# A change to a kernel

A Trainium2 kernel in Tile for eight cores. Each change is traced through the code before it is run; then its result is given, and at the end why.

## The inputs

From the reference program:

~~~python
D_MODEL = 1024
BATCH = 1
SEQ = 512
DEPTH = 1
GRID_W = 64
CTX_LEN = 256
NORM_EPS = 1e-6
ROPE_BASE = 10000.0
MASK_VALUE = -1e30
DA_HEADS = 4
DA_HEAD_DIM = 64
Q_BLOCK = 128
WA_HEADS = 8
WA_KV_HEADS = 2
WA_GROUP = WA_HEADS // WA_KV_HEADS
WA_HEAD_DIM = 64
WINDOW = 128
BAND_BLOCK = WINDOW
QA_COLS = DA_HEADS * 2 * DA_HEAD_DIM
KA_COLS = DA_HEADS * 2 * DA_HEAD_DIM
VA_COLS = DA_HEADS * 2 * DA_HEAD_DIM
QB_COLS = WA_HEADS * WA_HEAD_DIM
KB_COLS = WA_KV_HEADS * WA_HEAD_DIM
VB_COLS = WA_KV_HEADS * WA_HEAD_DIM
IN_COLS = QA_COLS + KA_COLS + VA_COLS + QB_COLS + KB_COLS + VB_COLS
SPLIT_POINTS = [QA_COLS, QA_COLS + KA_COLS, QA_COLS + KA_COLS + VA_COLS,
                QA_COLS + KA_COLS + VA_COLS + QB_COLS,
                QA_COLS + KA_COLS + VA_COLS + QB_COLS + KB_COLS]
DA_OUT = DA_HEADS * 2 * DA_HEAD_DIM
WA_OUT = WA_HEADS * WA_HEAD_DIM
MIX_WIDTH = DA_OUT + WA_OUT
N_EXPERTS = 32
TOP_K = 4
D_EXPERT = 1024
SWIGLU_LIMIT = 7.0
def setup_float32(seed: int = 0) -> dict:
    key = jax.random.key(0)
    ks = jax.random.split(key, 24)
    D, L, E, F = D_MODEL, DEPTH, N_EXPERTS, D_EXPERT
    nrm = lambda k, s: jax.random.normal(k, s, jnp.float32)
    return {
        "x": nrm(ks[0], (BATCH, SEQ, D)),
        "c": nrm(ks[1], (BATCH, D)),
        "ctx": nrm(ks[2], (BATCH, CTX_LEN, D)),
        "c_ctx": nrm(ks[3], (D,)),
        "w_mod": nrm(ks[4], (L, D, 6 * D)) * (0.5 * D ** -0.5),
        "b_mod": nrm(ks[5], (L, 6 * D)) * 0.02,
        "norm1_g": 1.0 + 0.05 * nrm(ks[6], (L, D)),
        "w_in": nrm(ks[7], (L, D, IN_COLS)) * D ** -0.5,
        "lam_q1": 0.1 * nrm(ks[8], (L, DA_HEAD_DIM)),
        "lam_k1": 0.1 * nrm(ks[9], (L, DA_HEAD_DIM)),
        "lam_q2": 0.1 * nrm(ks[10], (L, DA_HEAD_DIM)),
        "lam_k2": 0.1 * nrm(ks[11], (L, DA_HEAD_DIM)),
        "subln_g": 1.0 + 0.05 * nrm(ks[12], (L, 2 * DA_HEAD_DIM)),
        "sink": 0.5 * nrm(ks[13], (L, WA_HEADS)),
        "w_out": nrm(ks[14], (L, MIX_WIDTH, D)) * MIX_WIDTH ** -0.5,
        "norm2_g": 1.0 + 0.05 * nrm(ks[15], (L, D)),
        "w_router": nrm(ks[16], (L, D, E)) * D ** -0.5,
        "b_router": 0.01 * nrm(ks[17], (L, E)),
        "w_gate_up": nrm(ks[18], (L, E, D, 2 * F)) * D ** -0.5,
        "b_gate_up": 0.01 * nrm(ks[19], (L, E, 2 * F)),
        "w_down": nrm(ks[20], (L, E, F, D)) * F ** -0.5,
        "b_down": 0.01 * nrm(ks[21], (L, E, D)),
        "final_g": 1.0 + 0.05 * nrm(ks[22], (D,)),
    }
def setup_float32(seed=0):
    import zlib
    import numpy as np
    out = dict(_drawn_inputs(seed))
    spreads = {}
    factors = {'norm1_g': 4.751,
     'lam_q1': 3.79,
     'lam_k1': 26.336,
     'lam_q2': 64.0,
     'subln_g': 4.238,
     'sink': 8.0,
     'b_router': 19.688,
     'b_gate_up': 42.533,
     'b_down': 52.503,
     'lam_k2': 3.713,
     'norm2_g': 2.863}
    for name, (base, spread) in spreads.items():
        noise = np.random.default_rng([zlib.crc32(name.encode()), seed]).standard_normal(out[name].shape)
        drawn = base * np.exp(spread * noise) if base else spread * noise
        out[name] = __import__('jax').numpy.asarray(drawn.astype(out[name].dtype))
    for name, factor in factors.items():
        out[name] = (out[name] * factor).astype(out[name].dtype)
    return out
def setup_inputs():
    return {k: jnp.asarray(v).astype(jnp.bfloat16) for k, v in setup_float32(0).items()}
~~~

## The kernel

This version passes the check below. Parts that the changes do not touch are left out, as marked.

~~~python
import numpy as np
from concourse import mybir
import concourse.bass as bass
BF = mybir.dt.bfloat16
F16 = mybir.dt.float16
F32 = mybir.dt.float32
I32 = mybir.dt.int32
AX = ("core_a", "core_b", "hbm")
ALU = mybir.AluOpType
ACT = mybir.ActivationFunctionType
XAX = mybir.AxisListType.X
G8 = [list(range(8))]
PSUM = bass.MemoryType.PSUM
C = 128
EPS = 1e-6
def input_shard_spec():
    return {
        "w_gate_up": (None, AX, None, None),
        "w_down": (None, AX, None, None),
        "b_gate_up": (None, AX, None),
        "sink": (None, AX),
    }
def _rope_tables():
    nf = 16
    inv = (10000.0 ** (-np.arange(nf, dtype=np.float64) / nf)).astype(np.float32)
# ... lines 26 to 36 left out
def _rot_T():
    R = np.zeros((128, 128), np.float32)
    for m in range(128):
        if m % 32 < 16:
            R[m, m + 16] = -1.0
        else:
            R[m, m - 16] = 1.0
    return R.T.copy()
def kernel(tc, ins, outs):
# ... lines 46 to 58 left out
    V, S, P, T = nc.vector, nc.scalar, nc.gpsimd, nc.tensor
    dma = nc.sync.dma_start
    adma = nc.scalar.dma_start
    with tc.tile_pool(name="const", bufs=1) as cp, tc.tile_pool(name="wts", bufs=2) as wp:
        rowsA = cp.tile([16, 128], BF, name="rowsA")
        rowsM = cp.tile([2, 128], BF, name="rowsM")
        rowsB = cp.tile([30, 128], BF, name="rowsB")
        v8 = lambda t: t.rearrange("a (k p) -> (a k) p", p=128)
        ident_b = cp.tile([128, 128], BF, name="ident_b")
        epsc = cp.tile([128, 1], F32, name="epsc")
        V.memset(epsc[:], EPS)
        dummy = cp.tile([128, 2], F32, name="dummy")
# ... lines 71 to 74 left out
        onef = cp.tile([128, 128], F32, name="onef")
        V.memset(onef[:], 1.0)
        nhalf = cp.tile([128, 8], F32, name="nhalf")
        V.memset(nhalf[:], -0.5)
        ones_h = cp.tile([128, 128], F16, name="ones_h")
        V.memset(ones_h[:], 1.0)
        ones_b = cp.tile([1, 128], BF, name="ones_b")
        V.memset(ones_b[:], 1.0)
        mean_b = cp.tile([128, 2], BF, name="mean_b")
        V.memset(mean_b[:, 0:1], 1.0 / 128)
        V.memset(mean_b[:, 1:2], 1.0 / 1024)
        iota_h = cp.tile([128, 128], F16, name="iota_h")
        P.iota(iota_h[:], [[1, 128]], base=0, channel_multiplier=0, allow_small_or_imprecise_dtypes=True)
        ident_h = cp.tile([128, 128], F16, name="ident_h")
        ident_f = cp.tile([128, 128], F32, name="ident_f")
        cols = cp.tile([128, 48], F32, name="cols")
        sil = cp.tile([128, 16], F16, name="sil")
        mod1 = cp.tile([128, 16, 2], F32, name="mod1")
        mod2 = cp.tile([128, 32], F32, name="mod2")
        lamsink = cp.tile([128, 6], F32, name="lamsink")
        x2T = cp.tile([128, 8, 64], F32, name="x2T")
        ysend = cp.tile([128, 8, 64], F16, name="ysend")
        ysendb = cp.tile([64, 8, 64], F16, name="ysendb")
        yra = cp.tile([128, 8, 64], F16, name="yra")
        yrb = cp.tile([64, 8, 64], F16, name="yrb")
        xTo = cp.tile([128, 8, 64], BF, name="xTo")
        small = cp.tile([1, 4, 64], BF, name="small")
        snk = cp.tile([1, 1], BF, name="snk")
        rt = cp.tile([128, 1280], F16, name="rt")
# ... lines 104 to 107 left out
        cb = cp.tile([128, 256], BF, name="cb")
        ml_b = cb[:, 0:128]
        mr_b = cb[:, 128:256]
        woa = cp.tile([128, 4, 1024], BF, name="woa")
        wob = cp.tile([64, 8, 1024], BF, name="wob")
        wr = cp.tile([128, 8, 32], BF, name="wr")
        brb = cp.tile([1, 32], BF, name="brb")
        bdn = cp.tile([32, 1024], BF, name="bdn")
        bgr = cp.tile([32, 256], BF, name="bgr")
        gb = cp.tile([128, 2, 32], F32, name="gb")
        a2 = cp.tile([128, 8], F32, name="a2")
        wrf = cp.tile([128, 8, 32], F32, name="wrf")
        sln = cp.tile([128, 1], F32, name="sln")
        x1 = cp.tile([128, 8, 64], F32, name="x1")
        crow = cp.tile([64, 32], F32, name="crow")
        wr32 = cp.tile([128, 8, 32], F32, name="wr32")
        brf = cp.tile([1, 32], F32, name="brf")
        sh2 = mod2[:, 8:16]
        ring = {}
        def chunk(gate=None):
            i = len(ring)
            if i >= 48:
                return
            e, c = divmod(i, 12)
            t = wp.tile([128, 2048], BF, name="w", bufs=24)
            ring[i] = t
            if gate is not None:
                P.tensor_copy(t[0:1, 0:1], gate)
            if c < 8:
# ... lines 137 to 141 left out
        with tc.tile_pool(name="ph1", bufs=1) as p1:
            hxT = p1.tile([128, 8, 768], F16, name="hxT")
            wq = p1.tile([128, 8, 128], BF, name="wq")
            wk = p1.tile([128, 8, 128], BF, name="wk")
            wv = p1.tile([128, 8, 192], BF, name="wv")
            wm2 = p1.tile([128, 8, 512], BF, name="wm2")
            xo = p1.tile([64, 1024], BF, name="xo")
            p0c = tc.tile_pool(name="ph0", bufs=1)
            p0 = p0c.__enter__()
            wm1 = p0.tile([128, 8, 256], BF, name="wm1")
            x_sb = p0.tile([128, 6, 1024], BF, name="x_sb")
# ... lines 153 to 159 left out
            with tc.tile_pool(name="ps1", bufs=1, space=PSUM, reuse_waits="tile") as pp:
                V.tensor_copy(ident_h[:], ident_b[:])
                V.tensor_copy(ident_f[:], ident_b[:])
                pr = pp.tile([128, 16], BF, name="pr", tag="s", bufs=2)
                T.transpose(pr[:], rowsA[:, :], ident_b[0:16, 0:16])
                V.tensor_copy(cols[:, 0:16], pr[:])
                et = p0.tile([128, 16], F32, name="et")
# ... lines 167 to 171 left out
                pm = pp.tile([128, 2, 2], F32, name="pm", tag="s", bufs=2)
# ... lines 173 to 175 left out
                prm = pp.tile([128, 2], BF, name="prm", tag="t", bufs=5)
                T.transpose(prm[:], rowsM[:, :], ident_b[0:2, 0:2])
                V.tensor_copy(cols[:, 16:18], prm[:])
                ms1 = p0.tile([128, 2, 2], F32, name="ms1")
# ... lines 180 to 185 left out
                ss = p0.tile([128, 6], F32, name="ss")
                xn = p0.tile([128, 6, 1024], F16, name="xn")
                def sumsq(n, eng):
                    if eng is S:
                        S.activation(xn[:, n, :], x_sb[:, n, :], ACT.Square, accum_out=ss[:, n:n + 1])
                    else:
                        V.scalar_tensor_tensor(xn[:, n, :], x_sb[:, n, :], 1.0, x_sb[:, n, :], ALU.mult, ALU.mult,
                                               accum_out=ss[:, n:n + 1])
                def rstd(n):
                    V.tensor_scalar(ss[:, n:n + 2], ss[:, n:n + 2], 1.0 / 1024, EPS, ALU.mult, ALU.add)
                    P.tensor_tensor(ss[:, n:n + 2], ss[:, n:n + 2], nhalf[:, 0:2], ALU.pow)
                def scale(n, eng):
                    for m, e in zip((n, n + 1), eng):
                        if e is S:
                            S.activation(xn[:, m, :], x_sb[:, m, :], ACT.Copy, scale=ss[:, m:m + 1])
                        else:
                            V.tensor_scalar(xn[:, m, :], x_sb[:, m, :], ss[:, m:m + 1], None, ALU.mult)
                warm = pp.tile([128, 512], F32, name="warm", tag="w", bufs=1)
                def warmup(src, n):
                    for _ in range(n):
                        T.matmul(warm[:], ident_b[:], src, start=True, stop=True)
# ... lines 207 to 243 left out
                prb = pp.tile([128, 30], BF, name="prb", tag="s", bufs=2)
# ... lines 245 to 247 left out
                amod = p0.tile([128, 8, 2], F32, name="amod")
# ... lines 249 to 253 left out
                for k in range(8):
                    pt = pp.tile([128, 4, 128], F16, name="pt", tag="t", bufs=5)
# ... lines 256 to 262 left out
                for k in range(8):
                    pt = pp.tile([128, 2, 128], F16, name="ptc", tag="t", bufs=5)
# ... lines 265 to 272 left out
            pAc = tc.tile_pool(name="phA", bufs=1, reuse_waits="tile")
            pA = pAc.__enter__()
            q16 = pA.tile([128, 512], F16, name="q16")
            k16 = pA.tile([128, 512], F16, name="k16")
            qrA = pA.tile([128, 512], F16, name="qrA")
            qrB = pA.tile([128, 512], F16, name="qrB")
            P.memset(qrA[64:128, :], 0.0)
            P.memset(qrB[0:64, :], 0.0)
            v16 = pA.tile([128, 6, 192], F16, name="v16")
            kr = pA.tile([128, 768], F16, name="kr")
            nm = pA.tile([128, 8], F32, name="nm")
            sm = pA.tile([128, 8], F32, name="sm")
            with tc.tile_pool(name="ps2", bufs=1, space=PSUM, reuse_waits="tile") as pp:
                def rope(dst, src, tag):
                    rp = pp.tile([128, 512], F32, name="rp", tag=tag, bufs=1)
                    T.matmul(rp[:], rotT_h, src, start=True, stop=True)
                    t1 = pA.tile([128, 512], F32, name="t1", bufs=2)
                    t2 = pA.tile([128, 512], F32, name="t2", bufs=2)
                    P.tensor_tensor(t1[:], src, cos_h, ALU.mult)
                    V.tensor_tensor(t2[:], rp[:], sin_h, ALU.mult)
                    for d_, rs in dst:
                        V.tensor_tensor(d_[rs, :], t1[rs, :], t2[rs, :], ALU.add)
                def vproj(n):
                    pv = pp.tile([128, 512], F32, name="pv", tag="tp", bufs=2)[:, 0:384]
                    for u in range(2):
                        for k in range(8):
                            T.matmul(pv[:, u * 192:(u + 1) * 192], hxT[:, k, (n + u) * 128:(n + u + 1) * 128], wv[:, k, :],
                                     start=k == 0, stop=k == 7)
                    S.copy(v16[:, n:n + 2, :], pv.rearrange("p (u f) -> p u f", u=2))
                ps = pp.tile([128, 512], F32, name="psk", tag="tp", bufs=2)
# ... lines 303 to 305 left out
                ps = pp.tile([128, 512], F32, name="psq", tag="tp", bufs=2)
# ... lines 307 to 311 left out
                ps = pp.tile([128, 512], F32, name="psc", tag="tp", bufs=2)
# ... lines 313 to 320 left out
                ops_ = pp.tile([128, 512], F32, name="o", tag="o", bufs=1)
                def scores(i):
                    n = i % 4
                    st = pp.tile([128, 1024], F32, name="st", tag="s2", bufs=2)
# ... lines 325 to 340 left out
                def soft(i, st):
                    sc, nk, tiles = st
                    V.tensor_reduce(nm[:, i:i + 1], sc, XAX, ALU.max, negate=True)
                    Pm = pA.tile([128, 768], F16, name="Pm", bufs=3)
                    S.activation(Pm[:, 0:nk], sc, ACT.Exp, bias=nm[:, i:i + 1], accum_out=sm[:, i:i + 1])
                    return Pm, tiles
                def turn(i, st):
                    Pm, tiles = st
                    V.reciprocal(sm[:, i:i + 1], sm[:, i:i + 1])
                    dg = pA.tile([128, 128], F16, name="dg", bufs=3)
                    V.tensor_scalar(dg[:], ident_h[:], sm[:, i:i + 1], None, ALU.mult)
                    nt = len(tiles)
                    pT = pA.tile([128, 6, 128], F16, name="pT", bufs=3)
                    for g0 in range(0, nt, 4):
                        ge = min(nt, g0 + 4)
                        tp = pp.tile([128, 4, 128], F32, name="tp", tag="tp", bufs=2)
# ... lines 357 to 362 left out
                    return pT, tiles
                def values(i, st):
                    pT, tiles = st
                    n = i % 4
                    ops, dst, vsl = (ops_[0:64, :], ysendb, slice(128, 192)) if i < 4 else (ops_, ysend, slice(0, 128))
                    for t, kt in enumerate(tiles):
                        T.matmul(ops[:, n * 128:(n + 1) * 128], v16[:, kt, vsl], pT[:, t, :], start=t == 0, stop=t == len(tiles) - 1)
                    V.tensor_copy(dst[:, 2 * n:2 * n + 2, :].rearrange("p s t -> p (s t)"), ops[:, n * 128:(n + 1) * 128])
                def modulation2(j):
                    if j == 0:
                        prb = pp.tile([128, 30], BF, name="prb2", tag="m", bufs=1)
                        T.transpose(prb[:], rowsB[:, :], ident_b[0:30, 0:30])
                        V.tensor_copy(cols[:, 26:48], prb[:, 8:30])
                        md["p"] = pp.tile([128, 4], F32, name="pm2", tag="m", bufs=1)
                        md["s"] = pA.tile([128, 4], F32, name="ms2")
# ... lines 378 to 380 left out
                    if j < 3:
                        return
                    V.tensor_tensor(ms2[:], pm2[:], cols[:, 42:46], ALU.add)
                    with tc.collective(replica_groups=G8, shared_outs=[mod2[:]], sems=1) as cc:
                        inc = cc.remote_dma_broadcast_einops(
# ... lines 386 to 388 left out
                def extras():
                    po = pp.tile([128, 8, 64], BF, name="po", tag="m", bufs=1)
# ... lines 391 to 393 left out
                    lt = pA.tile([1, 2, 64], F32, name="lt")
                    sv = small[:].rearrange("o (a b) d -> o a b d", b=2)
                    V.tensor_tensor(lt[:], sv[:, :, 0, :], sv[:, :, 1, :], ALU.mult)
                    l2 = pA.tile([1, 2], F32, name="l2")
                    V.tensor_reduce(l2[:], lt[:], XAX, ALU.add)
                    S.activation(l2[:], l2[:], ACT.Exp)
                    ls = pA.tile([1, 6], F32, name="ls")
                    P.memset(ls[:], 0.0)
                    nl = pA.tile([1, 2], F32, name="nl")
                    V.tensor_tensor(nl[:, 0:1], l2[:, 1:2], l2[:, 0:1], ALU.subtract)
                    V.tensor_scalar(nl[:, 0:1], nl[:, 0:1], -0.2, None, ALU.add)
                    V.tensor_scalar(nl[:, 1:2], nl[:, 0:1], -1.0, None, ALU.mult)
                    V.tensor_tensor(nl[:, 1:2], nl[:, 1:2], nl[:, 0:1], ALU.max)
# ... lines 407 to 411 left out
                    pl = pp.tile([128, 6], F32, name="pl", tag="m", bufs=1)
                    T.matmul(pl[:], onef[0:1, :], ls[:], start=True, stop=True)
                    V.tensor_copy(lamsink[:], pl[:])
                    V.tensor_scalar(sln[:], cols[:, 46:47], 0.8, None, ALU.mult)
                    P.tensor_copy(wr32[:], wr[:])
                    P.tensor_copy(brf[:], brb[:])
                    pb = pp.tile([128, 2, 32], BF, name="pbias", tag="m", bufs=1)
                    T.transpose(pb[:, 0, :], bgr[:, 0:256:2], ident_b[0:32, 0:32])
                    T.transpose(pb[:, 1, :], bgr[:, 1:256:2], ident_b[0:32, 0:32])
                    V.tensor_copy(gb[:, 0, :], pb[:, 0, :])
                    V.tensor_scalar(gb[:, 1, :], pb[:, 1, :], 1.0, None, ALU.add)
                sts, exs, tts = {}, {}, {}
                sts[0] = scores(0)
                sts[1] = scores(1)
                vproj(4)
                for i in range(10):
# ... lines 428 to 441 left out
                    if i == 5:
# ... lines 443 to 445 left out
                        for _ in range(2):
                            chunk(yrb[0:1, 0, 0:1])
                with tc.collective(replica_groups=G8, shared_outs=[yra[:]], sems=1) as cc:
                    inc2 = cc.remote_dma_broadcast_einops(yra[:], ysend[:], remote_sem=cc.sems[0], rearrange="R p S f -> S p R f")
                    cc.wait_inc(cc.sems[0], inc2, acquire=[yra[:]])
                px = pp.tile([128, 8, 64], F32, name="px", tag="m", bufs=1)
                for k in range(8):
                    for h in range(8):
                        T.matmul(px[:, k, :], wob[:, h, k * 128:(k + 1) * 128], yrb[:, h, :], start=h == 0, stop=h == 7)
                for k in range(8):
                    S.activation(x1[:, k, :], px[:, k, :], ACT.Copy, scale=mod2[:, k:k + 1])
            pAc.__exit__(None, None, None)
        p3c = tc.tile_pool(name="ph3", bufs=1)
        p3 = p3c.__enter__()
        hx2all = p3.tile([128, 4, 1024], F16, name="hx2all")
        gall = p3.tile([128, 4, 4], F32, name="gall")
        frecv = p3.tile([128, 8, 4, 128], F16, name="frecv")
        gT = p3.tile([32, 64], F16, name="gT")
        fgd = p3.tile([128, 8, 128], BF, name="fgd")
        fgr = p3.tile([8, 128], BF, name="fgr")
        fgc = p3.tile([128, 8], F32, name="fgc")
        for _ in range(6):
            chunk(yra[0:1, 0, 0:1])
        with tc.tile_pool(name="ph2", bufs=1) as p2, tc.tile_pool(name="ps4", bufs=1, space=PSUM, reuse_waits="tile") as pp:
            pd = pp.tile([128, 2], F32, name="pd", tag="a", bufs=2)
            px2 = [pp.tile([128, 4, 64], F32, name="px2a", tag="b", bufs=1)]
            pcr = pp.tile([64, 32], F32, name="pcr", tag="l", bufs=1)
            px2.append(pp.tile([128, 4, 64], F32, name="px2b", tag="b2", bufs=1))
            warm = pp.tile([128, 512], F32, name="warm3", tag="w", bufs=1)
            shw = p2.tile([128, 8, 64], F32, name="shw")
            S.copy(shw[0:1, 0, 0:1], yra[0:1, 0, 0:1])
            S.copy(shw[:], sh2.unsqueeze(2).to_broadcast([128, 8, 64]))
            yv = yra[:].rearrange("p (h c) t -> p h c t", c=2)
            d1 = p2.tile([128, 4, 64], F32, name="d1")
            V.tensor_scalar(d1[:], yv[:, :, 1, :], lamsink[:, 1:2], None, ALU.mult)
            d = p2.tile([128, 4, 64], F32, name="d")
            V.scalar_tensor_tensor(d[:], yv[:, :, 0, :], lamsink[:, 0:1], d1[:], ALU.mult, ALU.add)
            dsq = p2.tile([128, 4, 64], BF, name="dsq")
            V.tensor_tensor(dsq[:], d[:], d[:], ALU.mult)
            for c in range(2):
                T.matmul(pd[:, c:c + 1], dsq[:, 2 * c:2 * c + 2, :].rearrange("p h t -> p (h t)"), mean_b[:, 0:1], start=True, stop=True)
            for k in range(8):
                T.matmul(pcr[:], shw[:, k, :], wr32[:, k, :], start=k == 0, stop=False)
            T.matmul(pcr[:], onef[0:1, 0:64], brf[:], start=False, stop=True)
            S.copy(crow[:], pcr[:])
            for _ in range(3):
                T.matmul(warm[:, 0:256], ident_b[:], dsq[:].rearrange("p h t -> p (h t)"), start=True, stop=True)
            rd = p2.tile([128, 2], F32, name="rd")
            V.tensor_scalar(rd[:], pd[:], lamsink[:, 4:5], 1e-36, ALU.add, ALU.max)
            P.tensor_tensor(rd[:], rd[:], nhalf[:, 0:2], ALU.pow)
            dgr = p2.tile([128, 2, 128], F32, name="dgr")
            V.tensor_scalar(dgr[:, 0, :], ident_f[:], rd[:, 0:1], None, ALU.mult)
            S.activation(dgr[:, 1, :], ident_f[:], ACT.Copy, scale=rd[:, 1:2])
            prd = pp.tile([128, 256], F32, name="prd", tag="a", bufs=2)
            T.matmul(prd[:], onef[:], dgr[:].rearrange("p c j -> p (c j)"), start=True, stop=True)
            ya = p2.tile([128, 4, 64], F16, name="ya")
            V.scalar_tensor_tensor(ya[:].rearrange("p h t -> p (h t)"), d[:].rearrange("p h t -> p (h t)"), sln[:], prd[:],
                                   ALU.mult, ALU.mult)
            x1b = p2.tile([128, 8, 64], F32, name="x1b")
            V.tensor_copy(x1b[0:1, 0, 0:1], ya[0:1, 0, 0:1])
            V.tensor_tensor(x1b[:], x1[:], xTo[:], ALU.add)
            V.tensor_scalar(a2[:], mod2[:, 16:24], 1.0, None, ALU.add)
            V.tensor_tensor(a2[:], a2[:], cols[:, 26:34], ALU.mult)
            V.tensor_tensor(wrf[:], wr32[:], a2[:].unsqueeze(2).to_broadcast([128, 8, 32]), ALU.mult)
            xsq = p2.tile([128, 8, 64], BF, name="xsq")
            for k in range(8):
                for h in range(4):
                    T.matmul(px2[k // 4][:, k % 4, :], woa[:, h, k * 128:(k + 1) * 128], ya[:, h, :], start=h == 0, stop=h == 3)
            pvr = pp.tile([64, 1], F32, name="pvr", tag="a", bufs=2)
            plg = pp.tile([64, 32], F32, name="plog", tag="l", bufs=1)
            ptrs = []
            for hh in range(2):
                ks = slice(hh * 4, hh * 4 + 4)
                V.tensor_tensor(x2T[:, ks, :], px2[hh][:], mod2[:, hh * 4:hh * 4 + 4].unsqueeze(2).to_broadcast([128, 4, 64]), ALU.mult)
                V.tensor_tensor(x2T[:, ks, :], x2T[:, ks, :], x1b[:, ks, :], ALU.add)
                S.activation(xsq[:, ks, :], x2T[:, ks, :], ACT.Square)
            for hh in range(2):
                for k in range(hh * 4, hh * 4 + 4):
                    T.matmul(pvr[:], xsq[:, k, :], mean_b[:, 1:2], start=k == 0, stop=k == 7)
                ptr = pp.tile([64, 512], F32, name="ptr", tag="c", bufs=2)
# ... lines 526 to 528 left out
            for k in range(8):
                T.matmul(plg[:], x2T[:, k, :], wrf[:, k, :], start=k == 0, stop=k == 7)
            r2 = p2.tile([64, 1], F32, name="r2")
            V.tensor_scalar(r2[:], pvr[:], EPS, None, ALU.add)
            P.tensor_tensor(r2[:], r2[:], nhalf[0:64, 0:1], ALU.pow)
            hx2t = p2.tile([64, 1024], F16, name="hx2t")
            S.activation(hx2t[:, 0:512], ptrs[0][:], ACT.Copy, scale=r2[:])
            S.activation(hx2t[:, 512:1024], ptrs[1][:], ACT.Copy, scale=r2[:])
            lg = p2.tile([64, 32], F32, name="lg")
            V.scalar_tensor_tensor(lg[:], plg[:], r2[:], crow[:], ALU.mult, ALU.add)
            m8 = p2.tile([64, 8], F32, name="m8")
            V.max(m8[:], lg[:])
            sel = p2.tile([64, 32], F32, name="sel")
            V.tensor_scalar(sel[:], lg[:], m8[:, 3:4], None, ALU.is_ge)
            nmx = p2.tile([64, 1], F32, name="nmx")
            V.tensor_scalar(nmx[:], m8[:, 0:1], -1.0, None, ALU.mult)
            ex = p2.tile([64, 32], F32, name="ex")
            S.activation(ex[:], lg[:], ACT.Exp, bias=nmx[:])
            S.activation(dummy[0:64, 1:2], ex[:, 0:1], ACT.Sigmoid)
            gs = p2.tile([64, 1], F32, name="gs")
            ex2 = p2.tile([64, 32], F32, name="ex2")
            V.scalar_tensor_tensor(ex2[:], ex[:], 1.0, sel[:], ALU.mult, ALU.mult, accum_out=gs[:])
            V.reciprocal(gs[:], gs[:])
            gsend = p2.tile([64, 32], F32, name="gsend")
# ... lines 553 to 563 left out
            pgt = pp.tile([32, 64], F32, name="pgt", tag="a", bufs=2)
            T.transpose(pgt[:], gsend[:], ident_f[0:64, 0:64])
            V.tensor_copy(gT[:], pgt[:])
            wrm = p2.tile([128, 512], BF, name="wrm")
            V.memset(wrm[:], 0.0)
            for src, n in ((sel, 4), (gsend, 2)):
                V.tensor_copy(wrm[0:1, 0:1], src[0:1, 0:1])
                for _ in range(n):
                    T.matmul(warm[:], ident_b[:], wrm[:], start=True, stop=True)
        P.tensor_copy(fgr[0:1, 0:1], gall[0:1, 0, 0:1])
        dma(out=fgr[:], in_=ins["final_g"][:].rearrange("(k p) -> k p", p=128))
        while len(ring) < 24:
            chunk(gall[0:1, 0, 0:1])
        sel4 = p3.tile([128, 4, 4], F16, name="sel4")
        V.tensor_scalar(sel4[:], gall[:], 0.0, None, ALU.is_gt)
        g16 = p3.tile([128, 4, 4], F16, name="g16")
        V.tensor_copy(g16[:], gall[:])
        pos = p3.tile([128, 4, 4], F32, name="pos")
        cnt = p3.tile([128, 4], F32, name="cnt")
        off = p3.tile([128, 4, 4], F32, name="off")
        with tc.tile_pool(name="ps5", bufs=1, space=PSUM) as pp:
            pc = pp.tile([128, 16], F32, name="pc")
            T.matmul(pc[:], tri_h, sel4[:].rearrange("p q e -> p (q e)"), start=True, stop=False)
            for q in range(3):
                T.matmul(pc[:, 4 * q + 4:16].rearrange("p (q e) -> p q e", e=4), ones_h[:],
                         sel4[:, q:q + 1, :].to_broadcast([128, 3 - q, 4]), start=False, stop=q == 2)
            V.tensor_scalar(off[:], sel4[:], -4096.0, 4096.0, ALU.mult, ALU.add)
            V.tensor_tensor(pos[:].rearrange("p q e -> p (q e)"), pc[:], off[:].rearrange("p q e -> p (q e)"), ALU.add)
        pMc = tc.tile_pool(name="phM", bufs=1, reuse_waits="tile")
        pM = pMc.__enter__()
        fsend = [pM.tile([128, 8, 128], F16, name=f"fsend{i}") for i in range(4)]
        def prep(pp, e):
            Sm = pM.tile([128, 4, C], F16, name="Sm", bufs=2)
            for q in range(4):
                V.tensor_scalar(Sm[:, q, :], iota_h[:, 0:C], pos[:, q, e:e + 1], None, ALU.is_equal)
            XT = pM.tile([128, 8, C], F16, name="XT", bufs=2)
            for hh in range(2):
                px = pp.tile([128, 4, C], F32, name="pxt", tag="x", bufs=2)
                for k in range(4):
                    kk = hh * 4 + k
                    for q in range(4):
                        T.matmul(px[:, k, :], hx2all[:, q, kk * 128:(kk + 1) * 128], Sm[:, q, :], start=q == 0, stop=q == 3)
                for k in range(4):
                    kk = hh * 4 + k
                    if k % 2:
                        V.tensor_scalar(XT[:, kk, :], px[:, k, :], a2[:, kk:kk + 1], sh2[:, kk:kk + 1], ALU.mult, ALU.add)
                    else:
                        S.activation(XT[:, kk, :], px[:, k, :], ACT.Identity, bias=sh2[:, kk:kk + 1], scale=a2[:, kk:kk + 1])
            return Sm, XT
        def prep2(pp, e, Sm):
            pg = pp.tile([C, 512], F16, name="pg", tag="y", bufs=3)
            for q in range(4):
                T.transpose(pg[:, q * 128:(q + 1) * 128], Sm[:, q, :], ident_h[:])
            Ge = pM.tile([C, 512], F16, name="Ge", bufs=5)
            S.copy(Ge[:].rearrange("s (r q t) -> s q r t", r=8, q=4),
                   pg[:].rearrange("s (q r t) -> s q r t", q=4, r=8))
            pgs = pp.tile([C, 1], F32, name="pgs", tag="y", bufs=3)
            for q in range(4):
                T.matmul(pgs[:], Sm[:, q, :], g16[:, q, e:e + 1], start=q == 0, stop=q == 3)
            gsl = pM.tile([C, 1], F32, name="gsl", bufs=2)
            V.tensor_copy(gsl[:], pgs[:])
            return Ge, gsl
        def gate_up_j(pp, wt, XT, b0, b1, dst):
            wv_ = wt[:].rearrange("p (k f) -> p k f", k=8)
            ph = pp.tile([128, 2, C], F32, name="ph", tag="h", bufs=3)
            for u in range(2):
                for k in range(8):
                    T.matmul(ph[:, u, :], wv_[:, k, u:256:2], XT[:, k, :], start=k == 0, stop=k == 7)
            g = pM.tile([128, C], F32, name="g", bufs=3)
            sg = pM.tile([128, C], F32, name="sg", bufs=3)
            ln = pM.tile([128, C], F32, name="ln", bufs=3)
            V.tensor_scalar(g[:], ph[:, 0, :], b0, 7.0, ALU.add, ALU.min)
            S.activation(sg[:], g[:], ACT.Sigmoid, scale=1.702)
            V.tensor_scalar(ln[:], ph[:, 1, :], b1, -6.0, ALU.add, ALU.max)
            P.tensor_tensor(g[:], g[:], sg[:], ALU.mult)
            V.scalar_tensor_tensor(dst, ln[:], 8.0, g[:], ALU.min, ALU.mult)
        def down(pp, wts, aT, gsl, nxt):
            ye = pM.tile([C, 1024], F16, name="ye", bufs=5)
            pys = [pp.tile([C, 512], F32, name=f"py{hh}", tag="y", bufs=3) for hh in range(2)]
            for j in range(8):
                wd = wts(j // 2)[:].rearrange("p (k f) -> p k f", k=2)
                for hh in range(2):
                    T.matmul(pys[hh][:], aT[:, j, :], wd[:, j % 2, hh * 512:(hh + 1) * 512], start=j == 0, stop=j == 7)
                if j % 2:
                    nxt()
            for hh in range(2):
                S.activation(ye[:, hh * 512:(hh + 1) * 512], pys[hh][:], ACT.Copy, scale=gsl[:])
            return ye
        def scatter(pp, res, ks=range(8), tag="y"):
            n = len(res)
            pfs = {}
            for k in ks:
                pfs[k] = pp.tile([128, 512], F32, name="pf", tag=tag, bufs=3)
                for i, (Ge, ye) in enumerate(res[:-1]):
                    T.matmul(pfs[k][:], ye[:, k * 128:(k + 1) * 128], Ge[:], start=i == 0, stop=False)
            Ge, ye = res[-1]
            for k in ks:
                T.matmul(pfs[k][:], ye[:, k * 128:(k + 1) * 128], Ge[:], start=n == 1, stop=True)
                dst = fsend[k // 2][:, :, (k % 2) * 64:(k % 2) * 64 + 64]
                V.tensor_tensor(dst, pfs[k][:].rearrange("p (s t) -> p s t", s=8), dst, ALU.add)
        res = []
        with tc.tile_pool(name="ps6", bufs=1, space=PSUM, reuse_waits="tile") as pp:
            Sm, XT = prep(pp, 0)
            pcn = pp.tile([128, 4], F32, name="pcn", tag="y", bufs=3)
            for q in range(4):
                T.matmul(pcn[:], ones_h[:], sel4[:, q, :], start=q == 0, stop=q == 3)
            V.tensor_copy(cnt[:], pcn[:])
            nb = p3.tile([128, 5], F32, name="nb")
            nbi = p3.tile([128, 5], I32, name="nbi")
            gt = p3.tile([128, 4], F32, name="gt")
            V.tensor_reduce(nb[:, 4:5], cnt[:], XAX, ALU.max)
            V.tensor_scalar(nb[:, 0:4], cnt[:], float(C), None, ALU.is_gt)
            for i in range(2, (511 // C) + 1):
                V.tensor_scalar(gt[:], cnt[:], float(C * i), None, ALU.is_gt)
                V.tensor_tensor(nb[:, 0:4], nb[:, 0:4], gt[:], ALU.add)
            V.tensor_copy(nbi[:], nb[:])
            for e in range(4):
                aT = pM.tile([128, 8, C], F16, name="aT", bufs=2)
                for j in range(8):
                    gate_up_j(pp, ring[e * 12 + j], XT, gb[:, 0, e * 8 + j:e * 8 + j + 1], gb[:, 1, e * 8 + j:e * 8 + j + 1], aT[:, j, :])
                    chunk()
                Sm0 = Sm
                if e < 3:
                    Sm, XT = prep(pp, e + 1)
                Ge, gsl = prep2(pp, e, Sm0)
                if e == 1:
                    for i in range(4):
                        V.tensor_copy(fsend[i][0:1, 0, 0:1], aT[0:1, 0, 0:1])
                        V.memset(fsend[i][:], 0.0)
                    pfg = pp.tile([128, 8], BF, name="pfg", tag="y", bufs=3)
                    T.transpose(pfg[:], fgr[:], ident_b[0:8, 0:8])
# ... lines 695 to 697 left out
                if e == 3:
                    rv = nc.values_load(nbi[0:1, 4:5], min_val=0, max_val=512)
                    with tc.If(rv > C):
                        with tc.For_i(0, 4, 1) as ev:
                            n_e = nc.values_load(nbi[0:1, 0:1], min_val=0, max_val=511 // C)
                            with tc.For_i(0, n_e, 1):
                                V.tensor_scalar(pos[:, :, 0:1], pos[:, :, 0:1], -float(C), None, ALU.add)
                                Smf, XTf = prep(pp, 0)
                                Gef, gslf = prep2(pp, 0, Smf)
                                aTf = pM.tile([128, 8, C], F16, name="aT", bufs=2)
                                wgu = ins["w_gate_up"][0].rearrange("e (k p) f -> p e k f", p=128)
                                with tc.For_i(0, 8, 1) as jv:
                                    wt = pM.tile([128, 2048], BF, name="fw", bufs=1)
                                    dma(out=wt[:].rearrange("p (o k f) -> p o k f", o=1, k=8),
                                        in_=wgu[:, bass.ds(ev, 1), :, bass.ds(jv * 256, 256)])
                                    bj = pM.tile([128, 2, 1], F32, name="bj", bufs=1)
                                    V.tensor_copy(bj[:], gb[:, :, bass.ds(jv, 1)])
                                    gate_up_j(pp, wt, XTf, bj[:, 0, :], bj[:, 1, :], aTf[:, bass.ds(jv, 1), :].rearrange("p o t -> p (o t)"))
                                wdn = ins["w_down"][0].rearrange("e (k p) f -> p e k f", p=128)
                                def dnw(i):
                                    if i not in got:
                                        wt = pM.tile([128, 2048], BF, name="fw", bufs=1)
                                        dma(out=wt[:].rearrange("p (o k f) -> p o k f", o=1, k=2),
                                            in_=wdn[:, bass.ds(ev, 1), 2 * i:2 * i + 2, :])
                                        got[i] = wt
                                    return got[i]
                                got = {}
                                one = [(Gef, down(pp, dnw, aTf, gslf, lambda: None))]
                                for k in range(8):
                                    scatter(pp, one, [k])
                            rot = pM.tile([128, 64], F32, name="rot", bufs=1)
# ... lines 729 to 735 left out
                            rotb = pM.tile([128, 2, 32], F32, name="rotb", bufs=1)
                            V.tensor_copy(rotb[:], gb[:])
                            V.tensor_copy(gb[:, :, 0:24], rotb[:, :, 8:32])
                res.append((Ge, down(pp, lambda i: ring[e * 12 + 8 + i], aT, gsl, chunk)))
            scatter(pp, res, range(3), "h")
            for k in range(3, 8):
                scatter(pp, res, [k], "h")
            with tc.collective(replica_groups=G8, shared_outs=[frecv[:]], sems=4) as cc:
                incs = [cc.remote_dma_broadcast_einops(frecv[:, :, i, :], fsend[i][:], remote_sem=cc.sems[i],
                                                       rearrange="R p S f -> S p R f") for i in range(4)]
                for i in range(4):
                    cc.wait_inc(cc.sems[i], incs[i], acquire=[frecv[:, :, i, :]])
        pMc.__exit__(None, None, None)
        with tc.tile_pool(name="ph4", bufs=1, reuse_waits="tile") as p4, tc.tile_pool(name="ps8", bufs=1, space=PSUM, reuse_waits="tile") as pp:
            oall = p4.tile([64, 8, 1024], BF, name="oall")
            x3 = p4.tile([128, 8, 64], F16, name="x3")
            xsq = p4.tile([128, 8, 64], BF, name="xsq3")
            ot = p4.tile([64, 1024], BF, name="ot")
            pms = pp.tile([64, 1], F32, name="pms")
            ptrs = [pp.tile([64, 512], F32, name=f"pto{h}") for h in range(2)]
            def summed(i):
                pm = pp.tile([128, 2, 64], F32, name="pmo", tag="pmo", bufs=2)
                for r in range(8):
                    T.matmul(pm[:].rearrange("p k t -> p (k t)"), ident_h[:], frecv[:, r, i, :], start=r == 0, stop=False)
                for kk in range(2):
                    T.matmul(pm[:, kk, :], bdn[:, (2 * i + kk) * 128:(2 * i + kk + 1) * 128], gT[:], start=False, stop=kk == 1)
                for kk in range(2):
                    k = 2 * i + kk
                    V.scalar_tensor_tensor(x3[:, k, :], pm[:, kk, :], mod2[:, 24 + k:25 + k], x2T[:, k, :], ALU.mult, ALU.add)
                S.activation(xsq[:, 2 * i:2 * i + 2, :], x3[:, 2 * i:2 * i + 2, :], ACT.Square)
            def turned(i):
                for k in (2 * i, 2 * i + 1):
                    T.matmul(pms[:], xsq[:, k, :], mean_b[:, 1:2], start=k == 0, stop=k == 7)
                for k in (2 * i, 2 * i + 1):
                    T.matmul(ptrs[k // 4][:, (k % 4) * 128:(k % 4) * 128 + 128], x3[:, k, :], fgd[:, k, :], start=True, stop=True)
            for i in range(4):
                summed(i)
# ... lines 773 to 775 left out
            r3 = p4.tile([64, 1], F32, name="r3")
# ... lines 777 to 790 left out
~~~

## The check

Each version is built for the chip and then run in the instruction-level simulator with its race detector on. The run must end, and the outputs must be finite and agree with the reference within bounds. A version can fail by a data race, a semaphore race, a deadlock, NaN or inf, wrong values, a read of memory that it has not written, or a refusal by the build. The simulator fills memory that was never written with NaN and refuses most reads of bytes that still belong to an earlier tile. Tile gives a tile its slot at its first write; tiles of one tag take their slots in the order in which the code first writes them, while other ready work may be reordered; a deadlock over slots is found when the kernel is built.

## Change 1, to the kernel above

~~~diff
--- before.py
+++ after.py
@@ -120,7 +120,6 @@
         sln = cp.tile([128, 1], F32, name="sln")
         x1 = cp.tile([128, 8, 64], F32, name="x1")
         crow = cp.tile([64, 32], F32, name="crow")
-        wr32 = cp.tile([128, 8, 32], F32, name="wr32")
         brf = cp.tile([1, 32], F32, name="brf")
         sh2 = mod2[:, 8:16]
         ring = {}
@@ -413,7 +412,6 @@
                     T.matmul(pl[:], onef[0:1, :], ls[:], start=True, stop=True)
                     V.tensor_copy(lamsink[:], pl[:])
                     V.tensor_scalar(sln[:], cols[:, 46:47], 0.8, None, ALU.mult)
-                    P.tensor_copy(wr32[:], wr[:])
                     P.tensor_copy(brf[:], brb[:])
                     pb = pp.tile([128, 2, 32], BF, name="pbias", tag="m", bufs=1)
                     T.transpose(pb[:, 0, :], bgr[:, 0:256:2], ident_b[0:32, 0:32])
@@ -469,12 +467,9 @@
         with tc.tile_pool(name="ph2", bufs=1) as p2, tc.tile_pool(name="ps4", bufs=1, space=PSUM, reuse_waits="tile") as pp:
             pd = pp.tile([128, 2], F32, name="pd", tag="a", bufs=2)
             px2 = [pp.tile([128, 4, 64], F32, name="px2a", tag="b", bufs=1)]
-            pcr = pp.tile([64, 32], F32, name="pcr", tag="l", bufs=1)
+            pcr = pp.tile([2, 32], F32, name="pcr", tag="l", bufs=1)
             px2.append(pp.tile([128, 4, 64], F32, name="px2b", tag="b2", bufs=1))
             warm = pp.tile([128, 512], F32, name="warm3", tag="w", bufs=1)
-            shw = p2.tile([128, 8, 64], F32, name="shw")
-            S.copy(shw[0:1, 0, 0:1], yra[0:1, 0, 0:1])
-            S.copy(shw[:], sh2.unsqueeze(2).to_broadcast([128, 8, 64]))
             yv = yra[:].rearrange("p (h c) t -> p h c t", c=2)
             d1 = p2.tile([128, 4, 64], F32, name="d1")
             V.tensor_scalar(d1[:], yv[:, :, 1, :], lamsink[:, 1:2], None, ALU.mult)
@@ -484,11 +479,7 @@
             V.tensor_tensor(dsq[:], d[:], d[:], ALU.mult)
             for c in range(2):
                 T.matmul(pd[:, c:c + 1], dsq[:, 2 * c:2 * c + 2, :].rearrange("p h t -> p (h t)"), mean_b[:, 0:1], start=True, stop=True)
-            for k in range(8):
-                T.matmul(pcr[:], shw[:, k, :], wr32[:, k, :], start=k == 0, stop=False)
-            T.matmul(pcr[:], onef[0:1, 0:64], brf[:], start=False, stop=True)
-            S.copy(crow[:], pcr[:])
-            for _ in range(3):
+            for _ in range(8):
                 T.matmul(warm[:, 0:256], ident_b[:], dsq[:].rearrange("p h t -> p (h t)"), start=True, stop=True)
             rd = p2.tile([128, 2], F32, name="rd")
             V.tensor_scalar(rd[:], pd[:], lamsink[:, 4:5], 1e-36, ALU.add, ALU.max)
@@ -506,13 +497,12 @@
             V.tensor_tensor(x1b[:], x1[:], xTo[:], ALU.add)
             V.tensor_scalar(a2[:], mod2[:, 16:24], 1.0, None, ALU.add)
             V.tensor_tensor(a2[:], a2[:], cols[:, 26:34], ALU.mult)
-            V.tensor_tensor(wrf[:], wr32[:], a2[:].unsqueeze(2).to_broadcast([128, 8, 32]), ALU.mult)
+            V.tensor_tensor(wrf[:], wr[:], a2[:].unsqueeze(2).to_broadcast([128, 8, 32]), ALU.mult)
             xsq = p2.tile([128, 8, 64], BF, name="xsq")
             for k in range(8):
                 for h in range(4):
                     T.matmul(px2[k // 4][:, k % 4, :], woa[:, h, k * 128:(k + 1) * 128], ya[:, h, :], start=h == 0, stop=h == 3)
             pvr = pp.tile([64, 1], F32, name="pvr", tag="a", bufs=2)
-            plg = pp.tile([64, 32], F32, name="plog", tag="l", bufs=1)
             ptrs = []
             for hh in range(2):
                 ks = slice(hh * 4, hh * 4 + 4)
@@ -526,6 +516,19 @@
                 ptrs.append(ptr)
                 for k in range(4):
                     T.transpose(ptr[:, k * 128:(k + 1) * 128], x2T[:, hh * 4 + k, :], ident_f[:])
+            shl = p2.tile([128, 8, 2], BF, name="shl")
+            V.tensor_copy(shl[0:1, 0, 0:1], ya[0:1, 0, 0:1])
+            V.tensor_copy(shl[:, :, 0], sh2)
+            V.tensor_tensor(shl[:, :, 1], sh2, shl[:, :, 0], ALU.subtract)
+            for k in range(8):
+                T.matmul(pcr[:], shl[:, k, :], wr[:, k, :], start=k == 0, stop=k == 7)
+            crow2 = p2.tile([2, 32], F32, name="crow2")
+            S.copy(crow2[:], pcr[:])
+            pcb = pp.tile([64, 32], F32, name="pcb", tag="l", bufs=1)
+            T.matmul(pcb[:], onef[0:2, 0:64], crow2[:], start=True, stop=False)
+            T.matmul(pcb[:], onef[0:1, 0:64], brf[:], start=False, stop=True)
+            S.copy(crow[:], pcb[:])
+            plg = pp.tile([64, 32], F32, name="plog", tag="l", bufs=1)
             for k in range(8):
                 T.matmul(plg[:], x2T[:, k, :], wrf[:, k, :], start=k == 0, stop=k == 7)
             r2 = p2.tile([64, 1], F32, name="r2")
@@ -592,13 +595,13 @@
         pMc = tc.tile_pool(name="phM", bufs=1, reuse_waits="tile")
         pM = pMc.__enter__()
         fsend = [pM.tile([128, 8, 128], F16, name=f"fsend{i}") for i in range(4)]
-        def prep(pp, e):
+        def prep(pp, e, tag="x", bufs=2):
             Sm = pM.tile([128, 4, C], F16, name="Sm", bufs=2)
             for q in range(4):
                 V.tensor_scalar(Sm[:, q, :], iota_h[:, 0:C], pos[:, q, e:e + 1], None, ALU.is_equal)
             XT = pM.tile([128, 8, C], F16, name="XT", bufs=2)
             for hh in range(2):
-                px = pp.tile([128, 4, C], F32, name="pxt", tag="x", bufs=2)
+                px = pp.tile([128, 4, C], F32, name="pxt", tag=tag, bufs=bufs)
                 for k in range(4):
                     kk = hh * 4 + k
                     for q in range(4):
@@ -623,9 +626,9 @@
             gsl = pM.tile([C, 1], F32, name="gsl", bufs=2)
             V.tensor_copy(gsl[:], pgs[:])
             return Ge, gsl
-        def gate_up_j(pp, wt, XT, b0, b1, dst):
+        def gate_up_j(pp, wt, XT, b0, b1, dst, tag="h"):
             wv_ = wt[:].rearrange("p (k f) -> p k f", k=8)
-            ph = pp.tile([128, 2, C], F32, name="ph", tag="h", bufs=3)
+            ph = pp.tile([128, 2, C], F32, name="ph", tag=tag, bufs=3)
             for u in range(2):
                 for k in range(8):
                     T.matmul(ph[:, u, :], wv_[:, k, u:256:2], XT[:, k, :], start=k == 0, stop=k == 7)
@@ -649,18 +652,16 @@
             for hh in range(2):
                 S.activation(ye[:, hh * 512:(hh + 1) * 512], pys[hh][:], ACT.Copy, scale=gsl[:])
             return ye
-        def scatter(pp, res, ks=range(8), tag="y"):
-            n = len(res)
-            pfs = {}
-            for k in ks:
-                pfs[k] = pp.tile([128, 512], F32, name="pf", tag=tag, bufs=3)
-                for i, (Ge, ye) in enumerate(res[:-1]):
-                    T.matmul(pfs[k][:], ye[:, k * 128:(k + 1) * 128], Ge[:], start=i == 0, stop=False)
-            Ge, ye = res[-1]
-            for k in ks:
-                T.matmul(pfs[k][:], ye[:, k * 128:(k + 1) * 128], Ge[:], start=n == 1, stop=True)
-                dst = fsend[k // 2][:, :, (k % 2) * 64:(k % 2) * 64 + 64]
-                V.tensor_tensor(dst, pfs[k][:].rearrange("p (s t) -> p s t", s=8), dst, ALU.add)
+        pfs = {}
+        def part(pp, res, k, tag="h", bufs=3, last=False):
+            pfs[k] = pp.tile([128, 512], F32, name="pf", tag=tag, bufs=bufs)
+            for i, (Ge, ye) in enumerate(res):
+                T.matmul(pfs[k][:], ye[:, k % 8 * 128:(k % 8 + 1) * 128], Ge[:], start=i == 0, stop=last and i == len(res) - 1)
+        def fin(k, one=None):
+            if one is not None:
+                T.matmul(pfs[k][:], one[1][:, k * 128:(k + 1) * 128], one[0][:], start=False, stop=True)
+            dst = fsend[k % 8 // 2][:, :, (k % 2) * 64:(k % 2) * 64 + 64]
+            V.tensor_tensor(dst, pfs[k][:].rearrange("p (s t) -> p s t", s=8), dst, ALU.add)
         res = []
         with tc.tile_pool(name="ps6", bufs=1, space=PSUM, reuse_waits="tile") as pp:
             Sm, XT = prep(pp, 0)
@@ -696,13 +697,15 @@
                     for k in range(8):
                         P.tensor_scalar(fgd[:, k, :], ident_b[:], fgc[:, k:k + 1], None, ALU.mult)
                 if e == 3:
+                    for k in range(3):
+                        part(pp, res, k)
                     rv = nc.values_load(nbi[0:1, 4:5], min_val=0, max_val=512)
                     with tc.If(rv > C):
                         with tc.For_i(0, 4, 1) as ev:
                             n_e = nc.values_load(nbi[0:1, 0:1], min_val=0, max_val=511 // C)
                             with tc.For_i(0, n_e, 1):
                                 V.tensor_scalar(pos[:, :, 0:1], pos[:, :, 0:1], -float(C), None, ALU.add)
-                                Smf, XTf = prep(pp, 0)
+                                Smf, XTf = prep(pp, 0, "y", 3)
                                 Gef, gslf = prep2(pp, 0, Smf)
                                 aTf = pM.tile([128, 8, C], F16, name="aT", bufs=2)
                                 wgu = ins["w_gate_up"][0].rearrange("e (k p) f -> p e k f", p=128)
@@ -712,7 +715,7 @@
                                         in_=wgu[:, bass.ds(ev, 1), :, bass.ds(jv * 256, 256)])
                                     bj = pM.tile([128, 2, 1], F32, name="bj", bufs=1)
                                     V.tensor_copy(bj[:], gb[:, :, bass.ds(jv, 1)])
-                                    gate_up_j(pp, wt, XTf, bj[:, 0, :], bj[:, 1, :], aTf[:, bass.ds(jv, 1), :].rearrange("p o t -> p (o t)"))
+                                    gate_up_j(pp, wt, XTf, bj[:, 0, :], bj[:, 1, :], aTf[:, bass.ds(jv, 1), :].rearrange("p o t -> p (o t)"), "y")
                                 wdn = ins["w_down"][0].rearrange("e (k p) f -> p e k f", p=128)
                                 def dnw(i):
                                     if i not in got:
@@ -724,7 +727,8 @@
                                 got = {}
                                 one = [(Gef, down(pp, dnw, aTf, gslf, lambda: None))]
                                 for k in range(8):
-                                    scatter(pp, one, [k])
+                                    part(pp, one, k + 8, "y", 3, True)
+                                    fin(k + 8)
                             rot = pM.tile([128, 64], F32, name="rot", bufs=1)
                             V.tensor_copy(rot[:, 0:16].rearrange("p (q e) -> p q e", q=4), pos[:])
                             V.tensor_copy(pos[:, :, 0:3], rot[:, 0:16].rearrange("p (q e) -> p q e", q=4)[:, :, 1:4])
@@ -737,9 +741,13 @@
                             V.tensor_copy(rotb[:], gb[:])
                             V.tensor_copy(gb[:, :, 0:24], rotb[:, :, 8:32])
                 res.append((Ge, down(pp, lambda i: ring[e * 12 + 8 + i], aT, gsl, chunk)))
-            scatter(pp, res, range(3), "h")
-            for k in range(3, 8):
-                scatter(pp, res, [k], "h")
+            for k in (3, 4):
+                part(pp, res[:3], k, "x", 2)
+            for k in range(5):
+                fin(k, res[3])
+            for k in range(5, 8):
+                part(pp, res, k, last=True)
+                fin(k)
             with tc.collective(replica_groups=G8, shared_outs=[frecv[:]], sems=4) as cc:
                 incs = [cc.remote_dma_broadcast_einops(frecv[:, :, i, :], fsend[i][:], remote_sem=cc.sems[i],
                                                        rearrange="R p S f -> S p R f") for i in range(4)]
~~~

### Trace

1. Inventory, in diff order.
- `wr32` and its GpSimd copy go.
- `pcr` shrinks to `[2, 32]`. `shw`, its two ScalarE copies, the nine fp32 matmuls and the early `crow` copy go. The warm-up loop grows from 3 to 8.
- `wrf` reads `wr` (BF).
- `plg` is created later. New SBUF tiles `shl [128,8,2]` BF and `crow2 [2,32]` F32, and a new PSUM tile `pcb` on tag "l".
- `prep` and `gate_up_j` get a tag argument.
- `scatter` is split into `part` and `fin`, with dictionary `pfs`.
- At `e == 3`, three partial sums are opened on "h" before the `If`. The fallback moves its PSUM tiles to "y".
- The tail uses "x" for k = 3, 4 and "h" for 5..7.

2. Removed `wr32`. Its printed readers were the `pcr` matmuls and `wrf`; both now read `wr`, which the removed copy also read. `wr` is filled in lines left out. The copy was bf16 to fp32, hence exact, so `wrf` gets the same values. VectorE takes bf16 and fp32 inputs together, both from SBUF partition 0. `brf` keeps its copy. Any `wr32` use in omitted lines cannot be seen; no printed line left has one.

3. `shl` values. `V.tensor_copy(shl[:, :, 0], sh2)` writes the rounded high part, 8 columns at step 2. `V.tensor_tensor(shl[:, :, 1], sh2, shl[:, :, 0], ALU.subtract)` writes the remainder. Shapes are [128,8] on all sides. Column 0 is read by the next VectorE instruction. The Trainium skill's VectorE page says the DRAIN does not make such a read safe, so a semaphore is needed; Tile tracks this read-after-write and emits it. The one-element write from `ya` comes first and is overwritten by the full column-0 write, so its value never reaches a matmul. Together the columns cover all 16 values per partition: no NaN bytes.

4. Is `sh2` ready? It is `mod2[:, 8:16]`, filled by the collective with `shared_outs=[mod2[:]]`. The old `shw` copy and the present `V.tensor_scalar(a2[:], mod2[:, 16:24], ...)` read that same tile under that same name; the dependency is on the tile. The `ya` anchor only delays it further.

5. The matmul sizes. k = 0: stationary `shl[:, 0, :]` [128,2], moving `wr[:, 0, :]` [128,32], output [2,32], start. k = 3 accumulates. k = 7 stops. Both operands are bf16 at partition 0. `S.copy(crow2[:], pcr[:])` fills both rows. Then `onef[0:2, 0:64]` [2,64] against `crow2` [2,32] gives [64,32]: every row is high plus low. `onef[0:1, 0:64]` against `brf` adds the bias with start=False into the same columns and partitions, whose bits the first matmul set. Result: shift·W + bias, as before.

6. Is two-term bf16 enough for the router? High plus low keeps about 16 significant bits of the shift, a relative error near 2^-17. It is multiplied by weights of about 1/32 and summed over 1024 terms, so a logit moves by some 1e-6 times the shift's size, the same for every token. Top-4 selection would change only for a gap that small; that is a slight residual risk.

7. Tag "l", bufs=1. First writes in order: `pcr`, `pcb`, `plg`. `pcb` needs `pcr` released by `S.copy(crow2[:], pcr[:])`; that copy depends only on the `pcr` matmuls. `plg` needs `S.copy(crow[:], pcb[:])`, which depends on `pcb`. `plg`'s last reader is the `lg` line after it. No cycle forms. Banks in ps4: a 2, b 1, b2 1, l 1, w 1, c 2 = 8.

8. The added warm matmuls write `warm[:, 0:256]` from `dsq`, start and stop each, with no later accumulation. Eight in place of three changes only time.

9. ps6 banks: x 2 + y 3 + h 3 = 8; every call passes bufs agreeing with its tag: "x",2, "y",3, "h",3. At `e == 3`, all eight `gate_up_j` calls for expert 3 precede the three `part` calls in code. Each `ph` is released by its two VectorE reads, so pfs[0..2] can take the three h slots.

10. Does anything ask for an "h" slot while they stay open? Inside the `If`, `gate_up_j(..., "y")`, `prep(pp, 0, "y", 3)` and `part(pp, one, k + 8, "y", 3, True)` use y. `prep2` and `down` use y already. `down` for expert 3 also uses y. The next h request is `part(pp, res, 5, last=True)`, after `fin(0..4)`. No wait on a held slot exists.

11. y rotation in the fallback. Two `pxt`, each read by VectorE and ScalarE into `XT`; then `pg` and `pgs`, each evacuated within `prep2`; one `ph` per jv trip; two `py`; then eight `pf`. At most two need be live together, with three slots. k + 8 runs 8..15, so pfs[0..2] are not overwritten; `k % 8 * 128` gives 0..896 and `k % 8 // 2` gives 0..3, with parity unchanged. n = 1: start True, stop `True and 0 == 0`; `fin(k + 8)` adds only.

12. Can the open sums lose their written bits across the `If`? The Trainium skill's PSUM page says a first matmul clears its whole bank in the quadrants it writes. pfs[0..2] occupy one full bank each (512 × 4 = 2048 bytes), and fallback starts go to y banks. So `fin(k, res[3])` with start=False finds bits set and adds expert 3 onto experts 0..2.

13. Is `part` fed correctly at `e == 3`? `res` then has entries 0, 1, 2; the append comes after `down`. k = 0: i = 0 start, i = 2 without stop. Live Ge: 0, 1, 2, 3 and Gef = 5 of 5 buffers. Live ye: 0, 1, 2, and then the fallback's or, after the `If`, 3 = at most 4 of 5 buffers. None is recycled while needed.

14. Tail. k = 3, 4 take the x slots, last used by `prep(pp, 3)` during e = 2, whose readers filled XT. `fin` for 0..4 adds `res[3]`. k = 5, 6, 7 reuse h slots in order after the adds of 0, 1, 2; each sums four experts, with stop at i = 3. All eight k are added once, giving both halves of every `fsend[i]` before the broadcast. The VectorE read-modify-writes of `dst` follow the fallback's and the memset of e = 1 through Tile's dependencies.

15. SBUF shrinks: 1 KiB of `wr32` and 2 KiB of `shw` go, against 32 and 128 bytes per partition.

16. Weighing. No fault follows from printed lines. The riskiest access is the start=False matmul in `fin` on banks held open across the `If`; inside it the "y" tag arguments of `gate_up_j` and `part` keep their tiles off tag "h". Next come the router's rounding and how Tile's builder handles PSUM tiles live across the block. A pass is forecast.

Verdict before the run: it passes the check (chance of passing: 85 in 100).

### Result

The version passed the check.

## Why change 1 passed

A near version deadlocked:

~~~text
concourse.bass_interp.DeadlockException: Deadlock detected!
Tile pf_2541 (needed by I-2542, InstMatmult from kernel.py::659) is waiting for a slot of tag 'y' of pool 'ps6' (bufs=3); all of that tag's slots are held by pf_2532, pf_2535, pf_2538.
If the tiles on a line above must be live at the same time, raise bufs= for their tag or give some of them another tag.
Core 0, ins I-2543, InstTensorTensor from kernel.py::664 deadlocked waiting for instruction I-2542, InstMatmult from kernel.py::659 to complete in instruction I-2543
Core 0, ins I-2545, InstMatmult from kernel.py::659 deadlocked waiting for instruction I-2542, InstMatmult from kernel.py::659 to start in instruction I-2545
[cut]
~~~

From that version to this one:

~~~diff
--- before.py
+++ after.py
@@ -657,9 +657,9 @@
             pfs[k] = pp.tile([128, 512], F32, name="pf", tag=tag, bufs=bufs)
             for i, (Ge, ye) in enumerate(res):
-                T.matmul(pfs[k][:], ye[:, k * 128:(k + 1) * 128], Ge[:], start=i == 0, stop=last and i == len(res) - 1)
+                T.matmul(pfs[k][:], ye[:, k % 8 * 128:(k % 8 + 1) * 128], Ge[:], start=i == 0, stop=last and i == len(res) - 1)
         def fin(k, one=None):
             if one is not None:
                 T.matmul(pfs[k][:], one[1][:, k * 128:(k + 1) * 128], one[0][:], start=False, stop=True)
-            dst = fsend[k // 2][:, :, (k % 2) * 64:(k % 2) * 64 + 64]
+            dst = fsend[k % 8 // 2][:, :, (k % 2) * 64:(k % 2) * 64 + 64]
             V.tensor_tensor(dst, pfs[k][:].rearrange("p (s t) -> p s t", s=8), dst, ALU.add)
         res = []
@@ -728,6 +728,6 @@
                                 one = [(Gef, down(pp, dnw, aTf, gslf, lambda: None))]
                                 for k in range(8):
-                                    part(pp, one, k, "y", 3, True)
-                                    fin(k)
+                                    part(pp, one, k + 8, "y", 3, True)
+                                    fin(k + 8)
                             rot = pM.tile([128, 64], F32, name="rot", bufs=1)
                             V.tensor_copy(rot[:, 0:16].rearrange("p (q e) -> p q e", q=4), pos[:])
~~~

The easiest place to break is the dictionary `pfs`, which both the open partial sums and the fallback use. Before the `If`, `part(pp, res, k)` stores tiles of tag "h" under 0, 1, 2; after it, `for k in range(5): fin(k, res[3])` looks those keys up again. `part(pp, one, k + 8, "y", 3, True)` and `fin(k + 8)` keep the fallback on keys 8 to 15, and `k % 8` restores the column slice and the `fsend` index.

In the near version `part(pp, one, k, "y", 3, True)` replaced entries 0 to 2 with fallback tiles of tag "y". The later `fin(0..2, res[3])` then wrote and read those tiles, so their slots could not be released inside the loop. The message fits: pf_2532, pf_2535, pf_2538 hold all three slots and pf_2541 waits, with I-2542 its matmul. Likely these are k = 0, 1, 2 and 3; the ids step by three, one tile, matmul and add per k.

The rule, from the message and the code: a tile keeps its slot until its last access in the program, and a reused Python key decides which tile that is. In the passing version each fallback tile ends at its own `fin(k + 8)`. That wrong sums would follow with more slots was not run.

On a chip. No chip run of this version is shown, and a pass in the simulator leaves that open.

The trace in hindsight. The forecast was right. Step 11 decided it: "k + 8 runs 8..15, so pfs[0..2] are not overwritten", which is the line the near version lacked. Step 10 supports it by finding no request for "h" while the three sums stay open, and step 14 by following the later `fin` calls. The result settles, for the simulator only, step 6's doubt about the split shift in the router and step 16's about PSUM tiles live across the block. Step 2 rested on left-out lines for the filling of `wr` and for other users of `wr32`.

To carry over. When a helper stores tiles in a shared dictionary and a later call looks them up by key, list every call that writes each key between the store and the lookup; a reused key both loses the first tile and prolongs the slot of the second.
